# A change to a kernel

A Trainium2 kernel in Tile. Each change is traced through the code before it is run; then its result is given, and at the end why.

## The inputs

From the reference program:

~~~python
D_MODEL = 1024
BATCH = 1
SEQ = 256
DEPTH = 2
BLOCK = 128
NORM_EPS = 1e-6
SWA_WINDOW = 128
SWA_HEADS = 4
SWA_KV_HEADS = 2
SWA_HEAD_DIM = 64
CONV_WIDTH = 256
CONV_K = 3
MLA_HEADS = 4
MLA_Q_RANK = 256
MLA_KV_RANK = 128
MLA_NOPE_DIM = 64
MLA_ROPE_DIM = 32
MLA_V_DIM = 64
ROPE_THETA = 10000.0
SB_HEADS = 4
SB_HEAD_DIM = 64
GROUP_WIDTH = 256
N_GROUPS = 4
D_MIX = GROUP_WIDTH * N_GROUPS
A_Q = SWA_HEADS * SWA_HEAD_DIM
A_KV = SWA_KV_HEADS * SWA_HEAD_DIM
SB_W = SB_HEADS * SB_HEAD_DIM
IN_SIZES = (A_Q, A_KV, A_KV,
            CONV_WIDTH, CONV_WIDTH, CONV_WIDTH,
            MLA_Q_RANK, MLA_KV_RANK, MLA_ROPE_DIM,
            SB_W, SB_W, SB_W,
            D_MIX)
D_IN = int(sum(IN_SIZES))
SPLIT_IDX = [int(v) for v in np.cumsum(IN_SIZES)[:-1]]
N_META = 16
DN_HEADS = 4
DN_DK = 128
DN_DV = 128
DN_KEY = DN_HEADS * DN_DK
DN_VAL = DN_HEADS * DN_DV
CONV_W = 4
CHUNK = 64
SA_HEADS = 8
SA_DH = 64
SA_W = SA_HEADS * SA_DH
IDX_HEADS = 8
IDX_DH = 64
K_MAX = 256
def setup_inputs(seed=0):
    out = dict(first_inputs(seed))
    for name, value in second_inputs(seed + 1).items():
        if name != "x":
            out[name + "_2"] = value
    return out
def setup_inputs(seed=0):
    import zlib
    import numpy as np
    out = dict(_drawn_inputs(seed))
    spreads = {}
    factors = {'attn_sinks': 2.828,
     'conv_b': 4.582,
     'mla_q_norm': 2.947,
     'dn_norm_g_2': 8.0,
     'b_grp_2': 8.0,
     'b_rtr_2': 7.144}
    for name, (base, spread) in spreads.items():
        noise = np.random.default_rng([zlib.crc32(name.encode()), seed]).standard_normal(out[name].shape)
        drawn = base * np.exp(spread * noise) if base else spread * noise
        out[name] = __import__('jax').numpy.asarray(drawn.astype(out[name].dtype))
    for name, factor in factors.items():
        out[name] = (out[name] * factor).astype(out[name].dtype)
    return out
~~~

## The kernel

This version passes the check below. Parts that the changes do not touch are left out, as marked.

~~~python
import numpy as np
import concourse.bass as bass
import concourse.tile as tile
from concourse import mybir
F = mybir.dt.float32
FR = mybir.dt.float32r
BF = mybir.dt.bfloat16
I32 = mybir.dt.int32
AF = mybir.ActivationFunctionType
OP = mybir.AluOpType
AX = mybir.AxisListType
PSUM = bass.MemoryType.PSUM
NEG = -1.0e30
D = 1024
TM1 = 256
CAP = 64
MAIN = 64
EPS = 1e-6
WARM0 = 20
ASIDE = ({0: (), 1: (), 2: ()}, {1: (), 2: (1,)})
EARLY = (0, 0), (1, 1)
FIRSTW = 3
PIECE = 512
WARM2 = 24, 10, 10
WARM1 = 8
GORD = (1, 3, 2, 0)
SEQ = (1, "conv", 3, 2, 0)
# ... lines 28 to 39 left out
    same = (j // 64) == (i // 64)
# ... lines 41 to 66 left out
_C = _consts()
MASKS = ["lt", "causal_neg", "window_neg", "dn_a", "dn_l", "lev1", "lev2", "lev4", "lev8", "lev16", "lev32", "lev1t", "ident"]
FIRST = ["freq", "eps6", "one", "ident"]
# ... lines 70 to 73 left out
NFIRST = sum(_COFF[_k][1] for _k in FIRST)
CONST = np.concatenate([_C[_k] for _k in _COFF], 1)
CMASK = np.concatenate([_C[_k] for _k in MASKS], 1)
# ... lines 77 to 89 left out
TT = ((0, 16), (16, 144), (144, 272))
ALPHA = float((2.0 * 2) ** 0.25)
def _cols(w, idx):
    return w[:, idx].reshape(8, 128, len(idx)).transpose(1, 0, 2).reshape(128, -1)
# ... lines 94 to 142 left out
def host2(inp):
# ... lines 144 to 148 left out
    order = ["iq", "dk", "dq", "dv", "dz", "sk", "sq", "sv"]
# ... lines 150 to 169 left out
    out["w2e"] = f("w2").reshape(2, 32, 2, 128, 1024).transpose(0, 1, 3, 2, 4).reshape(2, 32, 128, 2048)
    return {k: np.ascontiguousarray(v) for k, v in out.items()}
class K:
    def __init__(self, tc, ins, outs):
        self.tc, self.nc, self.ins, self.outs = tc, tc.nc, ins, outs
        self.flip = 0
        self.ring = 4
        self.ring2 = 11
    def c(self, name):
        o, n = _COFF[name]
        return self.cst[:, o:o + n]
    def b(self, name):
        o = MASKS.index(name) * 128
        return self.mask[:, o:o + 128]
    def ps(self, tag="ps"):
        return self.pp.tile([128, 512], F, name=tag, tag=tag, bufs=4)
    def sb(self, pool):
        def make(shape, name, dt=F, tag=None, bufs=1):
            n = int(np.prod(shape[1:])) * (2 if dt == BF else 4) * bufs
            self.rec[tag or name] = max(n, self.rec.get(tag or name, 0))
            return pool.tile(shape, dt, name=name, tag=tag or name, bufs=bufs)
        self.rec = {}
        return make
    def evac(self, out, in_, eng=None):
        nc = self.nc
        if eng is None:
            self.flip ^= 1
            eng = "a" if self.flip else "v"
        if eng == "a":
            nc.scalar.copy(out, in_)
        else:
            nc.vector.tensor_copy(out, in_)
    def setup(self, ctx):
        nc, tc = self.nc, self.tc
        self.cp = ctx.enter_context(tc.tile_pool(name="const", bufs=1))
        self.wp = ctx.enter_context(tc.tile_pool(name="wring", bufs=1))
        self.rp = ctx.enter_context(tc.tile_pool(name="resid", bufs=1))
        x = [self.rp.tile([128, 1024], F, name=f"x{t}", tag=f"h{t + 1}") for t in range(2)]
        self.pp = ctx.enter_context(tc.tile_pool(name="psum", bufs=4, space=PSUM))
        self.cst = self.cp.tile([128, CONST.shape[1]], F, name="cst")
        self.pos_i = self.cp.tile([128, 2], I32, name="pos_i")
        self.vec1 = [self.cp.tile([128, V1N], F, name=f"vec1_{l}") for l in range(2)]
        self.vec2 = [self.cp.tile([128, V2N], F, name=f"vec2_{l}") for l in range(2)]
# ... lines 213 to 218 left out
        self.h0 = self.rp.tile([128, 1024], F, name="h0", tag="h0")
        self.junk = self.cp.tile([128, 512], BF, name="junk")
        self.ident = self.c("ident")
        self.mask = self.cp.tile([128, CMASK.shape[1]], BF, name="mask")
        self.identb, self.causb, self.windb = self.b("ident"), self.b("causal_neg"), self.b("window_neg")
        self.onesb = self.cp.tile([128, 128], BF, name="onesb")
        nc.vector.memset(self.onesb, 1.0)
        self.zerob = self.cp.tile([128, 128], BF, name="zerob")
        nc.vector.memset(self.zerob, 0.0)
        self.mhalf = self.cp.tile([128, 8], F, name="mhalf")
        nc.vector.memset(self.mhalf, -0.5)
        return x
    def warm(self, n):
        p = self.ps().rearrange("p (i c) -> p i c", i=4)
        for i in range(n):
            m = self.nc.tensor.matmul(p, self.zerob, self.zerob[:, None, :].to_broadcast([128, 4, 128]), start=True, stop=True)
            self.tc.keep_in_program_order(m)
    def late(self, raw):
        nc = self.nc
        nc.sync.dma_start(self.cst[:, NFIRST:], self.ins["cst"][:, NFIRST:])
        nc.sync.dma_start(self.vec1[1], self.ins["vec1"][1])
        nc.sync.dma_start(self.h0[:16], self.ins["meta"])
        for l in range(2):
            nc.sync.dma_start(self.vec2[l], self.ins["vec2"][l])
        nc.sync.dma_start(raw, self.ins["cmask"])
        nc.vector.tensor_copy(self.mask, raw)
    def wtile(self, src, cols, k=8):
        w = self.wp.tile([128, 2048], F, name="w", tag="w", bufs=self.ring)
        self.nc.sync.dma_start(w[:, :k * cols], src)
        return w[:, :k * cols].rearrange("p (k c) -> p k c", k=k)
    def wsplit(self, sb, src, cols, k=8, tags=None, aside=0):
        nc = self.nc
        n = k * cols
        w = self.wp.tile([128, 2048], F, name="w", tag="w", bufs=self.ring)
# ... lines 253 to 267 left out
        return v(hi), v(lo)
    def act_set(self, name):
        return self.tc.keep_in_program_order(self.nc.scalar.preload_act_table_set(name)).ins
    def rsqrt(self, out, in_, scale, eps, mul=1.0):
        nc = self.nc
        nc.scalar.activation(out, in_, AF.Ln, bias=self.c(eps)[:in_.shape[0]], scale=scale)
        nc.scalar.activation(out, out, AF.Exp, scale=-0.5)
    def rope_tables1(self, tmp):
        nc = self.nc
        self.cs1 = self.cp.tile([128, 2, 2, 16], F, name="cs1")
# ... lines 278 to 300 left out
    def block1(self, x):
        with self.tc.tile_pool(name="act1", bufs=1, reuse_waits="tile") as ap:
# ... lines 303 to 320 left out
    def sums1(self, sb, x, t):
        ss = sb([128, 2], "ss", bufs=2)
        for hf in range(2):
            self.nc.scalar.activation(sb([128, 512], "junkx", BF, tag="bc"), x[t][:, hf * 512:(hf + 1) * 512], AF.Square,
                                      accum_out=ss[:, hf:hf + 1])
        return ss
    def rs1(self, sb, ss, n=128, eps=EPS):
        nc = self.nc
        b = sb([128, 1], "rsb", bufs=3)[:n]
        nc.vector.tensor_scalar(b, ss[:n, 0:1], 1.0 / D, eps, op0=OP.mult, op1=OP.add)
        rs = sb([128, 1], "rs", bufs=3)[:n]
        nc.scalar.activation(rs, ss[:n, 1:2], AF.Ln, bias=b, scale=1.0 / D)
        nc.scalar.activation(rs, rs, AF.Exp, scale=-0.5)
        return rs
    def scale1(self, sb, x, t, first=False):
        ss = self.sums1(sb, x, t)
        if first:
            rs = sb([128, 1], "rs", bufs=3)
            self.nc.gpsimd.tensor_add(rs, ss[:, 0:1], ss[:, 1:2])
            self.rpow(rs, rs, 1.0 / D, EPS)
        else:
            rs = self.rs1(sb, ss)
        hn = sb([128, 1024], "hn", tag="k4", bufs=4)
        for q in range(2):
            c = slice(q * 512, (q + 1) * 512)
            self.nc.vector.tensor_scalar(hn[:, c], x[t][:, c], rs, None, op0=OP.mult)
        return hn
    def pre1(self, sb, l, t, hn):
# ... lines 349 to 363 left out
    def layer1(self, l, x, sb):
# ... lines 365 to 368 left out
        V = lambda k, i=0: vec[:, V1OFF[k] + i:V1OFF[k] + i + 1]
# ... lines 370 to 390 left out
        def fm(u, half, p=None):
            w = unit(u)
            p = self.ps("mm")[:, :256] if p is None else p
            c = slice(half * 128, half * 128 + 128)
            for j, (a, b) in enumerate(((w[0], hh), (w[0], hl), (w[1], hh))):
                for k in range(8):
                    nc.tensor.matmul(p, a[:, k, c], b[:, k], start=j == 0 and k == 0, stop=j == 2 and k == 7)
            return p
        def tm(u, t, n):
            w = unit(u)
            p = self.ps("mm")[:, :n]
            s = slice(t * 128, (t + 1) * 128)
            for j, (a, b) in enumerate(((hh, w[0]), (hl, w[0]), (hh, w[1]))):
                for k in range(8):
                    nc.tensor.matmul(p, a[:, k, s], b[:, k], start=j == 0 and k == 0, stop=j == 2 and k == 7)
            return p
# ... lines 407 to 450 left out
        def gate(g):
            p = self.ps("mm")
            for i in range(2):
                fm(9 + g, i, p[:, i * 256:(i + 1) * 256])
                if i:
                    self.silu(sg[:, 2 * g:2 * g + 2].rearrange("p i q -> p (i q)"), p, sb([128, 512], "ge"))
                yield
            here.add(("g", g))
# ... lines 459 to 475 left out
        yh, yl = sb([128, 8, 256], "yh", FR), sb([128, 8, 256], "yl", FR)
# ... lines 477 to 491 left out
        def wait(*names):
            while not all(n in here for n in names):
                yield
# ... lines 495 to 515 left out
        def softmax(t, ps, scale, sinks):
            P = (k4("P1") if t else k2("P0")).rearrange("p (h k) -> p h k", h=4)
# ... lines 518 to 520 left out
            nm = sb([128, 4], "nm", bufs=4)
# ... lines 522 to 566 left out
        def attend():
# ... lines 568 to 603 left out
            for i in range(2):
                H = slice(i, 4, 2)
# ... lines 606 to 642 left out
            for hp in range(2):
                H = slice(2 * hp, 2 * hp + 2)
# ... lines 645 to 672 left out
            def c_terms(h):
                r = slice(64 * (h % 2), 64 * (h % 2) + 64)
                return [(qn[r, h // 2], kn[r, h // 2]), (qr[r, h // 2], kr[r])]
# ... lines 676 to 695 left out
            def a_terms(h):
                r = slice(64 * (h // 2), 64 * (h // 2) + 64)
                return [(aq[r, h % 2], ak[r])]
# ... lines 699 to 706 left out
        def norms():
            for g in GORD:
                yield from wait(g, ("g", g))
                finish(g)
                yield
# ... lines 712 to 718 left out
        gm = self.wp.tile([128, 2048], F, name="gm", tag="w", bufs=self.ring) if l else None
# ... lines 720 to 723 left out
        acc = {}
        def out(t, us, groups):
            for g in groups:
                for u in us:
                    hf = u // 2
                    if (t, hf) not in acc:
                        acc[t, hf] = self.ps("mm")
                    o = acc[t, hf][:, (u % 2) * 256:(u % 2 + 1) * 256]
                    w = unit(f"o{u}")
                    s = slice(t * 128, (t + 1) * 128)
                    for j, (a, b) in enumerate(((yh, w[0]), (yl, w[0]), (yh, w[1]))):
                        for k in (2 * g, 2 * g + 1):
                            nc.tensor.matmul(o, a[:, k, s], b[:, k], start=u % 2 == 0 and (g, j, k) == (GORD[0], 0, 2 * g),
                                             stop=u % 2 == 1 and (g, j, k) == (GORD[-1], 2, 2 * g + 1))
        def sums(t, hf, ss):
            p = acc[t, hf]
            nc.scalar.activation(self.junk, p, AF.Square, accum_out=ss[:, hf:hf + 1])
            nc.vector.tensor_mul(mx[t][:, hf * 512:(hf + 1) * 512], p, gpost[:, hf * 512:(hf + 1) * 512])
        def add(t, ss):
            rs = self.rs1(small, ss)
            for hf in range(2):
                c = slice(hf * 512, (hf + 1) * 512)
                nc.vector.scalar_tensor_tensor(x[t][:, c], mx[t][:, c], rs, x[t][:, c], op0=OP.mult, op1=OP.add)
        small = self.small if l else sb
        ssq = [small([128, 2], "ssq", bufs=2) for _ in range(2)]
        for us, groups in (((0, 1), GORD[:2]), ((2, 3), GORD[:2]), ((0, 1), GORD[2:3]), ((2, 3), GORD[2:3]),
                           ((0, 1), GORD[3:]), ((2, 3), GORD[3:])):
# ... lines 751 to 765 left out
        def post():
            sums(1, 0, ssq[1])
            add(1, ssq[1])
        return post
    def silu(self, out, p, e):
        nc = self.nc
        nc.scalar.activation(e, p, AF.Exp, scale=-1.0)
        nc.scalar.activation(e, e, AF.Ln, bias=self.c("one")[:e.shape[0]])
        nc.scalar.activation(e, e, AF.Exp, scale=-1.0)
        nc.vector.tensor_mul(out, e, p)
    def rpow(self, out, in_, scale, eps):
        nc = self.nc
        n = in_.shape[0]
        nc.gpsimd.tensor_scalar(out, in_, scale, eps, op0=OP.mult, op1=OP.add)
        nc.gpsimd.tensor_tensor(out, out, self.mhalf[:n, :in_.shape[1]], op=OP.pow)
    def rows(self, dst, l, name):
        src = self.ins["rows2"]
        off = src.offset + (l * 4 + ROWS2.index(name)) * 1024
        self.nc.scalar.dma_start(dst, bass.AP(tensor=src.tensor, offset=off, ap=[[0, 128], [512, 2], [1, 512]]))
        return [dst[:, 0], dst[:, 1]]
    def turned(self, h, tiles):
        res = {}
        for t in tiles:
            n = TT[t][1] - TT[t][0]
            for q in range(2):
                p = res[t, q] = self.ps()
                for c in range(4):
                    self.nc.tensor.transpose(p[:, c * 128:c * 128 + n], h[t][:n, (4 * q + c) * 128:(4 * q + c + 1) * 128],
                                             self.ident[:n, :n])
        return res
    def transposed(self, dst, h, tiles, lo=None, eng=None, got=None):
        nc = self.nc
        for (t, q), p in (got or self.turned(h, tiles)).items():
            a, b = TT[t]
            v = p.rearrange("p (c n) -> p c n", c=4)[:, :, :b - a]
            o = dst[:, 4 * q:4 * q + 4, a:b]
            if lo is None:
                self.evac(o, v, eng)
            else:
                nc.scalar.copy(o, v)
                nc.vector.tensor_sub(lo[:, 4 * q:4 * q + 4, a:b], v, o.bitcast(F))
    def spreads(self, u, s, n, load=False):
        nc = self.nc
        nm, q = s[:n, 2:3], s[:, 3:5]
        nc.vector.tensor_scalar(nm, s[:n, 0:1], s[:n, 1:2], -1.0 / D, op0=OP.add, op1=OP.mult)
        for hf in range(2):
            nc.scalar.activation(self.junk[:n], u[hf][:n], AF.Square, bias=nm, accum_out=q[:n, hf:hf + 1])
        return nm, self.rs1(self.small, q, n, 1e-5)
    def layernorm(self, items, g, b):
        nc = self.nc
        todo = []
        for out, u, s, n, (nm, rs), aside in items:
            v, o = [x[:n] for x in u], [out[:n, hf * 512:(hf + 1) * 512] for hf in range(2)]
            for hf in aside:
                nb = s[:n, 5:6]
                nc.gpsimd.tensor_mul(nb, nm, rs)
                nc.scalar.activation(v[hf], v[hf], AF.Identity, bias=nb, scale=rs)
                nc.gpsimd.tensor_mul(v[hf], v[hf], g[hf][:n])
                nc.gpsimd.tensor_add(o[hf], v[hf], b[hf][:n])
            todo.append((v, o, n, nm, rs, aside))
        for v, o, n, nm, rs, aside in todo:
            for hf in range(2):
                if hf not in aside:
                    nc.vector.scalar_tensor_tensor(v[hf], v[hf], nm, g[hf][:n], op0=OP.add, op1=OP.mult)
            for hf in range(2):
                if hf not in aside:
                    nc.vector.scalar_tensor_tensor(o[hf], v[hf], rs, b[hf][:n], op0=OP.mult, op1=OP.add)
    def block2(self, l, h):
        from contextlib import ExitStack
        last = l == 1
        with ExitStack() as ctx:
            ap = ctx.enter_context(self.tc.tile_pool(name=f"act2_{l}", bufs=1, reuse_waits="tile"))
            h1 = self.attn2(l, h, ap, last)
        with ExitStack() as ctx:
            ap = ctx.enter_context(self.tc.tile_pool(name=f"moe_{l}", bufs=1, reuse_waits="tile"))
            post = self.moe(l, h1, ap, last)
        post()
        return h1
    def attn2(self, l, h, ap, last):
        nc = self.nc
        sb = self.sb(ap)
        for tag, w, bufs in (("d2", 512, 16), ("d2m", 64, 10), ("s272", 275, 12), ("P", 432, 2), ("PT", 384, 2), ("sv", 1536, 1),
                             ("bias1", 136, 1), ("bias2", 136, 1), ("ki", 272, 1), ("misc", 272, 1), ("sml", 48, 1), ("ex", 36, 1),
                             ("m8", 8, 4), ("whi0", 2048, 1), ("wlo0", 2048, 1), ("hh", 2176, 1),
                             ("yh", 1088, 1), ("oh", 1088, 1), ("ol", 1088, 1), ("qi", 1088, 1), ("whi1", 2048, 1),
                             ("wlo1", 2048, 1), ("hl", 2176, 1), ("zo", 2176, 1), ("skq", 2176, 1), ("qkv", 3264, 1)):
            sb([128, w], tag, bufs=bufs)
        vec = self.vec2[l]
        V = lambda k, i=0, n=1: vec[:, V2OFF[k] + i:V2OFF[k] + i + n]
        self.lg = self.cp.tile([128, 3, 36], F, name="lg", tag="lg", bufs=1)
# ... lines 856 to 879 left out
        def proj(p, name, i):
            w = unit(name, i // 2)
            c = slice((i % 2) * 128, (i % 2) * 128 + (80 if name == "misc" else 128))
            for j, (a, x) in enumerate(((w[0], hh), (w[0], hl), (w[1], hh))):
                for k in range(8):
                    nc.tensor.matmul(p, a[:, k, c], x[:, k], start=j == 0 and k == 0, stop=j == 2 and k == 7)
        def fm(name, i):
            p = self.ps("mm")[:, :272]
            proj(p, name, i)
            return p
# ... lines 890 to 916 left out
        nc.scalar.activation(ga, ga, AF.Exp, scale=-1.0)
# ... lines 918 to 923 left out
        def decays():
            p = self.ps()
            for i, m in enumerate(("tri_in", "blk", "top", "bot")):
                w = self.c(m) if i < 2 else self.c(m).to_broadcast([128, 128])
                if i < 2:
                    nc.tensor.matmul(p[:16, 4 * i:4 * i + 4], w[:16, :16], gg[:16, 0], start=True, stop=True)
                nc.tensor.matmul(p[:, 8 + 8 * i:16 + 8 * i], w, gg[:, 1:3].rearrange("p t h -> p (t h)"), start=True, stop=True)
            nc.vector.tensor_copy(gc[:16, 0].rearrange("p a h -> p (a h)"), p[:16, 0:8])
            nc.vector.tensor_copy(gc[:, 1:3], p[:, 8:24].rearrange("p (a t h) -> p t a h", a=2, t=2))
            nc.scalar.activation(egl, p[:, 24:40].rearrange("p (c t h) -> p t c h", c=2, t=2), AF.Exp)
# ... lines 934 to 938 left out
        def squares(i):
            c = (4, 5, 6, 7, 0, 1, 2, 3)[i]
            sq = s272("sqk")
            nc.scalar.activation(sq, qkv[:, c], AF.Square)
            nc.tensor.matmul(pss[:8, :272], self.c("pick")[:, 7 - c:15 - c], sq, start=i == 0, stop=i == 7)
# ... lines 944 to 969 left out
        q0 = 16 if last else 0
        nq = 272 - q0
        def delta():
# ... lines 973 to 999 left out
            def tile_(t):
# ... lines 1001 to 1012 left out
                E = l4("dE")
# ... lines 1014 to 1016 left out
                DA, DL = l4("DA"), l4("DL")
# ... lines 1018 to 1026 left out
                AT, LT = DA, DL
# ... lines 1028 to 1032 left out
                X, XT = l4("dX"), l4("dXT")
# ... lines 1034 to 1044 left out
                while s <= top:
# ... lines 1046 to 1048 left out
                    M = l4("dM")
                    nc.vector.tensor_mul(M[:n, :, :n], hv(pm, n)[:n], bc(f"lev{s}"))
                    yield
                    if s < top:
# ... lines 1053 to 1057 left out
                        X = X2
# ... lines 1059 to 1063 left out
                    XT = XT2
# ... lines 1065 to 1095 left out
            S = None
            for t, (a, b) in enumerate(TT):
# ... lines 1098 to 1103 left out
                for c in range(2 if t else 1):
# ... lines 1105 to 1114 left out
                    if not (t == 2 and c == 1):
# ... lines 1116 to 1125 left out
                        S = S2
# ... lines 1127 to 1144 left out
        yh = big("yh", "yh", FR)
        oh, ol = big("oh", "oh", FR), big("ol", "ol", FR)
        def select():
            rcos, rsin = self.c("rcos"), self.c("rsin")
            def rope(dst, p):
                raw = s272("raw")
                self.evac(raw, p, "a")
                q = self.ps("mm")
                nc.tensor.matmul(q[:, :272], self.c("swap"), raw, start=True, stop=True)
                t = s272("rt")
                nc.vector.tensor_mul(t, q[:, :272], rsin)
                nc.gpsimd.tensor_mul(raw, raw, rcos)
                nc.vector.tensor_add(dst, raw, t)
# ... lines 1158 to 1223 left out
            OFF = {0: 416, 1: 0, 2: 144}
            def probs(hd):
                hp, r = hd // 2, slice(64 * (hd % 2), 64 * (hd % 2) + 64)
                P = sb([128, 432], "P", bufs=2)
# ... lines 1228 to 1244 left out
            P = probs(0)
            for hd in range(8):
# ... lines 1247 to 1260 left out
                PT = sb([128, 384], "PT", bufs=2)
                PM = s272("PM", 16)
# ... lines 1263 to 1271 left out
                P = nxt
            self.yl = yl
        order = (1, 2) if last else (1, 2, 0)
        acc = {}
        def out(hf, t, parts):
            a, b = TT[t]
            n = b - a
            p = acc[hf, t]
            for part in parts:
                hi, lo = (yh, self.yl) if part else (oh, ol)
                for g in range(2):
                    w = unit("wo", 2 * hf + g)
                    for j, (x, ww) in enumerate(((hi, 0), (lo, 0), (hi, 1))):
                        for k in range(4):
                            nc.tensor.matmul(p[:n, g * 256:(g + 1) * 256], x[:, k, a:b], w[ww][:, 4 * part + k],
                                             start=part == 0 and g == 0 and j == 0 and k == 0,
                                             stop=part == 1 and g == 1 and j == 2 and k == 3)
                        yield
        def early():
            for t in order:
                acc[0, t] = self.ps()
                yield from out(0, t, (0,))
# ... lines 1294 to 1296 left out
        first = run[0]
# ... lines 1298 to 1312 left out
        g1, b1 = self.rows(gb[:, 0:2], l, "ln1_g_2"), self.rows(gb[:, 2:4], l, "ln1_b_2")
# ... lines 1314 to 1316 left out
        def logits(t):
            a, b = TT[t]
            self.transposed(hT, h, [t], eng="a")
            yield
            p = self.ps()
            for k in range(8):
                nc.tensor.matmul(p[:b - a, :36], hT[:, k, a:b], wr[:, k], start=k == 0, stop=k == 7)
            nc.vector.tensor_add(self.lg[:b - a, t], p[:b - a, :36], V("brt", 0, 36)[:b - a])
            yield
        turn = {t: logits(t) for t in order}
        us = {t: sb([128, 6], "lnu_s", bufs=3) for t in order}
        for hf in range(2):
            for t in order:
                n = TT[t][1] - TT[t][0]
                if hf:
                    acc[hf, t] = self.ps("mm")
                for i, _ in enumerate(out(hf, t, (0, 1) if hf else (1,))):
                    if hf and t == 0 and i == 2:
                        next(turn[1])
                p = acc[hf, t]
                c = slice(hf * 512, (hf + 1) * 512)
                nc.vector.scalar_tensor_tensor(u[t][hf][:n], h[t][:n, c], ALPHA, p[:n], op0=OP.mult, op1=OP.add,
                                               accum_out=us[t][:n, hf:hf + 1])
                if hf:
                    self.layernorm([(h[t], u[t], us[t], n, self.spreads(u[t], us[t], n), ())], g1, b1)
        for t in order:
            for _ in turn[t]:
                pass
        return h
    def moe(self, l, h, ap, last):
        nc = self.nc
        sb = self.sb(ap)
        tiles = (1, 2) if last else (0, 1, 2)
        T = len(tiles)
        q0 = 16 if last else 0
        nr = self.ring2
        seq = [0]
        def wunit(src, cols, k):
            u = seq[0]
            seq[0] += 1
            u -= FIRSTW
            if u >= 0 and u % (nr + self.ring) < nr:
                w = sb([128, 2048], f"w2r{u % (nr + self.ring)}")
            else:
                w = self.wp.tile([128, 2048], F, name="w", tag="w", bufs=self.ring)
            self.tc.keep_in_program_order(nc.sync.dma_start(w, src))
            return w.rearrange("p (k c) -> p k c", k=k)
        for i in range(nr):
            sb([128, 2048], f"w2r{i}")
        lg = self.lg[:, 3 - T:]
        part = {}
# ... lines 1368 to 1380 left out
        S = lambda nm, n=None, dt=F: sb([128, T] + ([n] if n else []), nm, dt)
        wide = lambda x, n: x[:, :, None].to_broadcast([128, T, n])
        def first_max(x, n, m, at, hot):
            nc.vector.tensor_reduce(m, x, axis=AX.X, op=OP.max)
            c = S(f"rcand{n}", n)
            nc.vector.tensor_tensor(c, x, m[:, :, None].to_broadcast([128, T, n]), op=OP.is_equal)
            nc.vector.scalar_tensor_tensor(c, c, -64.0, iota(n), op0=OP.mult, op1=OP.add)
            nc.vector.tensor_reduce(at, c, axis=AX.X, op=OP.min)
            nc.vector.tensor_tensor(hot, c, at[:, :, None].to_broadcast([128, T, n]), op=OP.is_equal)
# ... lines 1390 to 1397 left out
        mk, at = S("rmk", 2), S("rat", 2)
# ... lines 1399 to 1433 left out
        nc.vector.scalar_tensor_tensor(code, wide(ga, 2), 8.0, at, op0=OP.mult, op1=OP.add)
        nc.vector.tensor_scalar(code, code, 512.0, 64.0 * 9 * 512 - 1, op0=OP.mult, op1=OP.add)
        rk = S("rrk", 32)
        nc.vector.scalar_tensor_tensor(rk, P4[:, :T], 1.0, sel, op0=OP.add, op1=OP.mult)
        rkm = {t: rk[:, j] for j, t in enumerate(tiles)}
        if not last:
            r2 = sb([48, 32], "rrk2")
            nc.vector.tensor_copy(r2, rk[:48, 0])
            nc.vector.tensor_copy(r2[32:48], rk[:16, 0])
            rkm[0] = r2
        rows = {0: 48, 1: 128, 2: 128}
        order = [t for t in (1, 2, 0) if t in tiles]
        def onehot(g):
            OH = {}
            for t in order:
                n = rows[t]
                OH[t] = sb([n, 4, CAP], f"OH{t}", FR, bufs=2)
                nc.vector.tensor_tensor(OH[t], self.c("i64")[:n, None, :].to_broadcast([n, 4, CAP]),
                                        rkm[t][:n, 4 * g:4 * g + 4, None].to_broadcast([n, 4, CAP]), op=OP.is_equal)
            return OH
        OH0 = onehot(0)
        self.count(sb, P4[:, T])
# ... lines 1456 to 1460 left out
        R = sb([128, 4, 272], "rowsR")
        def spread():
            for r in range(4):
                p = self.ps()
                for j, t in enumerate(tiles):
                    a, b = TT[t]
                    n = b - a
                    src = (code if r < 2 else gate)[:n, j, r % 2:r % 2 + 1]
                    nc.tensor.matmul(p[:, a:b], src.to_broadcast([n, 128]), self.ident[:n, :n], start=j == 0, stop=j == T - 1)
                self.evac(R[:, r, q0:], p[:, q0:272])
        acc = h
        pend = []
        fresh = [True]
        sums = {t: self.small([128, 6], "lns", bufs=3) for t in tiles}
        spread2 = {}
        halves = lambda x: [x[:, :512], x[:, 512:]]
        def flush(final=False):
            for t in order:
                a, b = TT[t]
                n = b - a
                for hf in range(2):
                    p = self.ps()
                    for j, (ot, ys) in enumerate(pend):
                        for m in range(2):
                            nc.tensor.matmul(p, ot[:, a:a + 128], ys[hf][m], start=j == 0 and m == 0,
                                             stop=j == len(pend) - 1 and m == 1)
                    c = slice(hf * 512, (hf + 1) * 512)
                    if fresh[0]:
                        nc.vector.scalar_tensor_tensor(acc[t][:n, c], h[t][:n, c], ALPHA, p[:n], op0=OP.mult, op1=OP.add)
                    else:
                        nc.vector.scalar_tensor_tensor(acc[t][:n, c], acc[t][:n, c], 1.0, p[:n], op0=OP.mult, op1=OP.add,
                                                       accum_out=sums[t][:n, hf:hf + 1])
                if final:
                    spread2[t] = self.spreads(halves(acc[t]), sums[t], n)
            fresh[0] = False
            pend.clear()
        def load13(i):
            return [[wunit(self.ins["w13"][l, 2 * i + s, :, q * 2048:(q + 1) * 2048], 512, 4) for q in range(2)]
                    for s in range(2)]
        def load2(i):
            return [wunit(self.ins["w2e"][l, 2 * i + s], 1024, 2) for s in range(2)]
        for g in range(8):
            OH = onehot(g) if g else OH0
            passes = [(x, OH[t]) for t in order for x in part[t]]
            xg = sb([128, 8, 4 * CAP], "xg", bufs=2)
            for k in range(0, 8, 2):
                p = self.ps()
                for kk in range(2):
                    for i, (x, o) in enumerate(passes):
                        nc.tensor.matmul(p[:, kk * 256:(kk + 1) * 256], x[:, (k + kk) * 128:(k + kk + 1) * 128],
                                         o.rearrange("p e c -> p (e c)"), start=i == 0, stop=i == len(passes) - 1)
                self.evac(xg[:, k:k + 2].rearrange("p k c -> p (k c)"), p)
            def first(pr, hook=None):
                i = 2 * g + pr
                w13 = load13(i)
                ph = self.ps("mm")
                for k in range(8):
                    if k == 4 and hook:
                        hook()
                    for s in range(2):
                        nc.tensor.matmul(ph[64 * s:64 * s + 64], xg[:, k, (2 * pr + s) * CAP:(2 * pr + s + 1) * CAP],
                                         w13[s][k // 4][:, k % 4], start=k == 0, stop=k == 7)
                ident = self.c("slot")[:, i:i + 1]
                ot = sb([128, 272], "ot", FR, bufs=3)
                o1 = sb([128, 272], "o1", bufs=2)
                gs = sb([128, 2], "gs", bufs=2)
                for k in range(2):
                    nc.vector.scalar_tensor_tensor(o1[:, q0:], R[:, k, q0:], ident, R[:, 2 + k, q0:], op0=OP.is_equal,
                                                   op1=OP.mult, accum_out=gs[:, k:k + 1])
                nc.vector.tensor_add(gs[:, 0:1], gs[:, 0:1], gs[:, 1:2])
                nc.vector.tensor_scalar(o1[:, q0:], R[:, 0, q0:], ident, None, op0=OP.is_equal)
                nc.vector.scalar_tensor_tensor(ot[:, q0:272], R[:, 1, q0:], ident, o1[:, q0:], op0=OP.is_equal, op1=OP.add)
                hid = sb([128, 256], "hid", bufs=2)
                nc.scalar.activation(hid, ph[:, :256], AF.Silu)
                nc.vector.scalar_tensor_tensor(hid, hid, gs[:, 0:1], ph[:, 256:], op0=OP.mult, op1=OP.mult)
                return ot, hid
            def turn(hid):
                p = self.ps()
                for f in range(2):
                    nc.tensor.transpose(p[:, f * 128:(f + 1) * 128], hid[:, f * 128:(f + 1) * 128], self.ident)
                hidT = sb([128, 2, 128], "hidT", bufs=2)
                self.evac(hidT.rearrange("p f c -> p (f c)"), p[:, :256], "a")
                return hidT
            def second(pr, ot, hidT, hook=None):
                w2 = load2(2 * g + pr)
                ys = []
                for hf in range(2):
                    if hf and hook:
                        hook()
                    p = self.ps("mm")
                    for f in range(2):
                        for s in range(2):
                            nc.tensor.matmul(p[64 * s:64 * s + 64], hidT[:, f, 64 * s:64 * s + 64],
                                             w2[s][:, f, hf * 512:(hf + 1) * 512], start=f == 0, stop=f == 1)
                    yh = sb([128, 512], "yh", FR, bufs=4)
                    yl = sb([128, 512], "yl", FR, bufs=4)
                    nc.scalar.copy(yh, p)
                    nc.vector.tensor_sub(yl, p, yh.bitcast(F))
                    ys.append((yh, yl))
                pend.append((ot, ys))
            if g == 7:
                self.overflow(l, tiles, sb, rkm, rows, R, part, acc, q0, sums)
            turned = []
            o0, h0 = first(0, spread if g == 0 else None)
            o1, h1 = first(1, lambda: turned.append(turn(h0)))
            second(0, o0, turned[0], lambda: turned.append(turn(h1)))
            if g == 7:
                flush()
            second(1, o1, turned[1])
            if g == 7:
                self.act_set("natural_log_exp_and_others")
                gb = self.wp.tile([128, 2, 1024], F, name="gb", tag="w", bufs=self.ring)
                src = self.ins["rows2"]
                for i in range(2):
                    off = src.offset + (l * 4 + 2 + i) * 1024
                    nc.sync.dma_start(gb[:, i], bass.AP(tensor=src.tensor, offset=off, ap=[[0, 128], [1, 1024]]))
            flush(g == 7)
        def post():
            self.layernorm([(acc[t], halves(acc[t]), sums[t], TT[t][1] - TT[t][0], spread2[t], ASIDE[l][t]) for t in order],
                           halves(gb[:, 0]), halves(gb[:, 1]))
        return post
    def count(self, sb, lengths):
        nc = self.nc
        mxc = sb([128, 1], "mxc")
        nc.vector.tensor_reduce(mxc, lengths, axis=AX.X, op=OP.max)
        self.rounds = (272 - MAIN + CAP - 1) // CAP
        cmp = sb([128, 5], "cmp")
        for r in range(self.rounds):
            nc.vector.tensor_scalar(cmp[:, r:r + 1], mxc, float(MAIN + CAP * r), None, op0=OP.is_gt)
        nr = sb([128, 1], "nr")
        nc.vector.tensor_reduce(nr, cmp[:, :self.rounds], axis=AX.X, op=OP.add)
        self.nri = sb([128, 1], "nri", I32)
        nc.vector.tensor_copy(self.nri, nr)
    def overflow(self, l, tiles, sb, rkm, rows, R, part, acc, q0, sums):
# ... lines 1595 to 1600 left out
        with tc.For_i(0, nrv, 1):
            nc.vector.tensor_scalar(base, base, float(CAP), None, op0=OP.add)
            nc.vector.memset(ef, -1.0)
            with tc.For_i(0, 32, 1) as e:
                w13 = []
                for q in range(2):
                    w = self.wp.tile([128, 2048], F, name="w", tag="w", bufs=self.ring)
                    nc.sync.dma_start(w, self.ins["w13"][l, bass.ds(e, 1), :, q * 2048:(q + 1) * 2048].rearrange("o p c -> p (o c)"))
                    w13.append(w.rearrange("p (k c) -> p k c", k=4))
                nc.vector.tensor_scalar(ef, ef, 1.0, None, op0=OP.add)
                oe = sb([128, 32], "oe")
                nc.vector.tensor_scalar(oe, self.c("i32"), ef, None, op0=OP.is_equal)
                xg = sb([128, 8, CAP], "oxg", tag="yh", bufs=4)
                OH = {}
                for t in tiles:
                    n = rows[t]
                    re = sb([128, 1], "ore", bufs=2)
                    scr = sb([128, 32], "oscr", bufs=2)
                    nc.vector.scalar_tensor_tensor(scr[:n], rkm[t][:n], 1.0, oe[:n], op0=OP.mult, op1=OP.mult, accum_out=re[:n])
                    nc.vector.tensor_sub(re[:n], re[:n], base[:n])
                    OH[t] = sb([n, 4, CAP], f"OH{t}", FR, bufs=2)[:, 0]
                    nc.vector.tensor_scalar(OH[t], self.c("s64")[:n], re[:n], None, op0=OP.is_equal)
                passes = [(x, OH[t]) for t in tiles for x in part[t]]
                for k in range(8):
                    p = self.ps()
                    for i, (x, o) in enumerate(passes):
                        nc.tensor.matmul(p[:, :CAP], x[:, k * 128:(k + 1) * 128], o, start=i == 0, stop=i == len(passes) - 1)
                    self.evac(xg[:, k], p[:, :CAP])
                ident = sb([128, 1], "oid")
                nc.vector.scalar_tensor_tensor(ident, ef, 512.0, base, op0=OP.mult, op1=OP.add)
                nc.vector.tensor_add(ident, ident, self.c("col"))
                ot = sb([128, 272], "ot", FR, bufs=3)
                o1 = sb([128, 272], "o1", bufs=2)
                gs = sb([128, 2], "gs", bufs=2)
                for k in range(2):
                    nc.vector.scalar_tensor_tensor(o1[:64, q0:], R[:64, k, q0:], ident[:64], R[:64, 2 + k, q0:],
                                                   op0=OP.is_equal, op1=OP.mult, accum_out=gs[:64, k:k + 1])
                nc.vector.tensor_add(gs[:64, 0:1], gs[:64, 0:1], gs[:64, 1:2])
                nc.vector.tensor_scalar(o1[:64, q0:], R[:64, 0, q0:], ident[:64], None, op0=OP.is_equal)
                nc.vector.scalar_tensor_tensor(ot[:64, q0:272], R[:64, 1, q0:], ident[:64], o1[:64, q0:], op0=OP.is_equal,
                                               op1=OP.add)
                ph = self.ps("mm")
                for k in range(8):
                    nc.tensor.matmul(ph[:64], xg[:, k], w13[k // 4][:, k % 4], start=k == 0, stop=k == 7)
                hid = sb([128, 256], "hid", bufs=2)
                w = self.wp.tile([128, 2048], F, name="w", tag="w", bufs=self.ring)
# ... lines 1647 to 1655 left out
                for hf in range(2):
# ... lines 1657 to 1659 left out
                    yh = sb([128, 512], "yh", FR, bufs=4)[:64]
# ... lines 1661 to 1663 left out
                    for t in tiles:
# ... lines 1665 to 1670 left out
                        nc.vector.scalar_tensor_tensor(acc[t][:n, c], acc[t][:n, c], 1.0, p2[:n], op0=OP.mult, op1=OP.add,
                                                       accum_out=sums[t][:n, hf:hf + 1])
def program(tc, ins, out):
    from contextlib import ExitStack
    nc = tc.nc
    with ExitStack() as ctx:
        k = K(tc, ins, None)
        x = k.setup(ctx)
        x = k.block1(x)
        h = [k.h0, *x]
        for l in range(2):
            h = k.block2(l, h)
        for t in range(2):
            nc.sync.dma_start(out[t], h[t + 1])
def kernel(**inputs):
    import concourse.bacc as bacc
    from concourse.bass_utils import run_bass_kernel_spmd
    arrays = {**host1(inputs), **host2(inputs)}
    nc = bacc.Bacc("TRN2", target_bir_lowering=False, num_devices=1, dynamic_dma_scratch_size=1024)
    ins = {n: nc.dram_tensor(n, a.shape, mybir.dt.from_np(a.dtype), kind="ExternalInput").ap() for n, a in arrays.items()}
    out = nc.dram_tensor("out", (2, 128, D), F, kind="ExternalOutput").ap()
    with tile.TileContext(nc) as tc:
        program(tc, ins, out)
    r = run_bass_kernel_spmd(nc, [arrays], core_ids=[0])
    return r.results[0]["out"].reshape(1, 256, D)
~~~

## The check

Each version is built for the chip and then run in the instruction-level simulator with its race detector on. The run must end, and the outputs must be finite and agree with the reference within bounds. A version can fail by a data race, a semaphore race, a deadlock, NaN or inf, wrong values, a read of memory that it has not written, or a refusal by the build. The simulator fills memory that was never written with NaN and refuses most reads of bytes that still belong to an earlier tile. Tile gives a tile its slot at its first write; tiles of one tag take their slots in the order in which the code first writes them, while other ready work may be reordered; a deadlock over slots is found when the kernel is built.

## Change 1, to the kernel above

~~~diff
--- before.py
+++ after.py
@@ -17,10 +17,12 @@
 MAIN = 64
 EPS = 1e-6
 WARM0 = 20
-ASIDE = ({0: (), 1: (), 2: ()}, {1: (), 2: (1,)})
-EARLY = (0, 0), (1, 1)
+ASIDE = ({0: (0,), 1: (), 2: ()}, {1: (), 2: ()})
+EARLY = (0, 0), (0, 1)
+RING2 = 12, 13
 FIRSTW = 3
 PIECE = 512
+WARM3 = 16, 16
 WARM2 = 24, 10, 10
 WARM1 = 8
 GORD = (1, 3, 2, 0)
@@ -174,7 +176,6 @@
         self.tc, self.nc, self.ins, self.outs = tc, tc.nc, ins, outs
         self.flip = 0
         self.ring = 4
-        self.ring2 = 11
     def c(self, name):
         o, n = _COFF[name]
         return self.cst[:, o:o + n]
@@ -330,7 +331,7 @@
         nc.vector.tensor_scalar(b, ss[:n, 0:1], 1.0 / D, eps, op0=OP.mult, op1=OP.add)
         rs = sb([128, 1], "rs", bufs=3)[:n]
         nc.scalar.activation(rs, ss[:n, 1:2], AF.Ln, bias=b, scale=1.0 / D)
-        nc.scalar.activation(rs, rs, AF.Exp, scale=-0.5)
+        self.rooted = nc.scalar.activation(rs, rs, AF.Exp, scale=-0.5)
         return rs
     def scale1(self, sb, x, t, first=False):
         ss = self.sums1(sb, x, t)
@@ -804,32 +805,38 @@
             else:
                 nc.scalar.copy(o, v)
                 nc.vector.tensor_sub(lo[:, 4 * q:4 * q + 4, a:b], v, o.bitcast(F))
-    def spreads(self, u, s, n, load=False):
+    def spreads(self, u, s, n, between=None):
         nc = self.nc
         nm, q = s[:n, 2:3], s[:, 3:5]
         nc.vector.tensor_scalar(nm, s[:n, 0:1], s[:n, 1:2], -1.0 / D, op0=OP.add, op1=OP.mult)
         for hf in range(2):
             nc.scalar.activation(self.junk[:n], u[hf][:n], AF.Square, bias=nm, accum_out=q[:n, hf:hf + 1])
+        if between:
+            between(nm)
         return nm, self.rs1(self.small, q, n, 1e-5)
     def layernorm(self, items, g, b):
         nc = self.nc
         todo = []
-        for out, u, s, n, (nm, rs), aside in items:
+        def scale(o, v, n, nm, aside):
+            for hf in range(2):
+                if hf not in aside:
+                    nc.vector.scalar_tensor_tensor(o[hf], v[hf], nm, g[hf][:n], op0=OP.add, op1=OP.mult)
+        for out, u, s, n, spread, aside in items:
             v, o = [x[:n] for x in u], [out[:n, hf * 512:(hf + 1) * 512] for hf in range(2)]
+            nm, rs = spread or self.spreads(u, s, n, lambda nm: scale(o, v, n, nm, aside))
             for hf in aside:
                 nb = s[:n, 5:6]
                 nc.gpsimd.tensor_mul(nb, nm, rs)
                 nc.scalar.activation(v[hf], v[hf], AF.Identity, bias=nb, scale=rs)
                 nc.gpsimd.tensor_mul(v[hf], v[hf], g[hf][:n])
                 nc.gpsimd.tensor_add(o[hf], v[hf], b[hf][:n])
-            todo.append((v, o, n, nm, rs, aside))
-        for v, o, n, nm, rs, aside in todo:
+            todo.append((v, o, n, nm, rs, aside, spread))
+        for v, o, n, nm, rs, aside, spread in todo:
+            if spread:
+                scale(o, v, n, nm, aside)
             for hf in range(2):
                 if hf not in aside:
-                    nc.vector.scalar_tensor_tensor(v[hf], v[hf], nm, g[hf][:n], op0=OP.add, op1=OP.mult)
-            for hf in range(2):
-                if hf not in aside:
-                    nc.vector.scalar_tensor_tensor(o[hf], v[hf], rs, b[hf][:n], op0=OP.mult, op1=OP.add)
+                    self.normed = nc.vector.scalar_tensor_tensor(o[hf], o[hf], rs, b[hf][:n], op0=OP.mult, op1=OP.add)
     def block2(self, l, h):
         from contextlib import ExitStack
         last = l == 1
@@ -1331,17 +1338,19 @@
                 if hf:
                     acc[hf, t] = self.ps("mm")
                 for i, _ in enumerate(out(hf, t, (0, 1) if hf else (1,))):
-                    if hf and t == 0 and i == 2:
+                    if hf and t == order[-1] and i == 2:
                         next(turn[1])
                 p = acc[hf, t]
                 c = slice(hf * 512, (hf + 1) * 512)
                 nc.vector.scalar_tensor_tensor(u[t][hf][:n], h[t][:n, c], ALPHA, p[:n], op0=OP.mult, op1=OP.add,
                                                accum_out=us[t][:n, hf:hf + 1])
                 if hf:
-                    self.layernorm([(h[t], u[t], us[t], n, self.spreads(u[t], us[t], n), ())], g1, b1)
-        for t in order:
-            for _ in turn[t]:
-                pass
+                    self.layernorm([(h[t], u[t], us[t], n, None, ())], g1, b1)
+        with self.tc.issue_after(self.rooted.ins), self.tc.issue_after(self.normed.ins):
+            for t in order:
+                for _ in turn[t]:
+                    pass
+        self.warm(WARM3[l])
         return h
     def moe(self, l, h, ap, last):
         nc = self.nc
@@ -1349,7 +1358,7 @@
         tiles = (1, 2) if last else (0, 1, 2)
         T = len(tiles)
         q0 = 16 if last else 0
-        nr = self.ring2
+        nr = RING2[l]
         seq = [0]
         def wunit(src, cols, k):
             u = seq[0]
@@ -1447,7 +1456,7 @@
             OH = {}
             for t in order:
                 n = rows[t]
-                OH[t] = sb([n, 4, CAP], f"OH{t}", FR, bufs=2)
+                OH[t] = sb([n, 4, CAP], f"OH{t}", FR)
                 nc.vector.tensor_tensor(OH[t], self.c("i64")[:n, None, :].to_broadcast([n, 4, CAP]),
                                         rkm[t][:n, 4 * g:4 * g + 4, None].to_broadcast([n, 4, CAP]), op=OP.is_equal)
             return OH
@@ -1502,7 +1511,7 @@
         for g in range(8):
             OH = onehot(g) if g else OH0
             passes = [(x, OH[t]) for t in order for x in part[t]]
-            xg = sb([128, 8, 4 * CAP], "xg", bufs=2)
+            xg = sb([128, 8, 4 * CAP], "xg")
             for k in range(0, 8, 2):
                 p = self.ps()
                 for kk in range(2):
@@ -1510,19 +1519,19 @@
                         nc.tensor.matmul(p[:, kk * 256:(kk + 1) * 256], x[:, (k + kk) * 128:(k + kk + 1) * 128],
                                          o.rearrange("p e c -> p (e c)"), start=i == 0, stop=i == len(passes) - 1)
                 self.evac(xg[:, k:k + 2].rearrange("p k c -> p (k c)"), p)
-            def first(pr, hook=None):
+            def first(pr, hook=None, at=4):
                 i = 2 * g + pr
                 w13 = load13(i)
                 ph = self.ps("mm")
                 for k in range(8):
-                    if k == 4 and hook:
+                    if k == at and hook:
                         hook()
                     for s in range(2):
                         nc.tensor.matmul(ph[64 * s:64 * s + 64], xg[:, k, (2 * pr + s) * CAP:(2 * pr + s + 1) * CAP],
                                          w13[s][k // 4][:, k % 4], start=k == 0, stop=k == 7)
                 ident = self.c("slot")[:, i:i + 1]
-                ot = sb([128, 272], "ot", FR, bufs=3)
-                o1 = sb([128, 272], "o1", bufs=2)
+                ot = sb([128, 272], "ot", FR, bufs=2)
+                o1 = sb([128, 272], "o1")
                 gs = sb([128, 2], "gs", bufs=2)
                 for k in range(2):
                     nc.vector.scalar_tensor_tensor(o1[:, q0:], R[:, k, q0:], ident, R[:, 2 + k, q0:], op0=OP.is_equal,
@@ -1558,22 +1567,23 @@
                     nc.vector.tensor_sub(yl, p, yh.bitcast(F))
                     ys.append((yh, yl))
                 pend.append((ot, ys))
-            if g == 7:
-                self.overflow(l, tiles, sb, rkm, rows, R, part, acc, q0, sums)
             turned = []
-            o0, h0 = first(0, spread if g == 0 else None)
+            o0, h0 = first(0, spread if g == 0 else None, 7)
             o1, h1 = first(1, lambda: turned.append(turn(h0)))
             second(0, o0, turned[0], lambda: turned.append(turn(h1)))
             if g == 7:
                 flush()
             second(1, o1, turned[1])
             if g == 7:
-                self.act_set("natural_log_exp_and_others")
                 gb = self.wp.tile([128, 2, 1024], F, name="gb", tag="w", bufs=self.ring)
                 src = self.ins["rows2"]
                 for i in range(2):
                     off = src.offset + (l * 4 + 2 + i) * 1024
                     nc.sync.dma_start(gb[:, i], bass.AP(tensor=src.tensor, offset=off, ap=[[0, 128], [1, 1024]]))
+            if g == 7:
+                self.overflow(l, tiles, sb, rkm, rows, R, part, acc, q0, sums)
+                nc.scalar.copy(sb([128, 1], "oid"), pend[-1][1][1][0][:, :1].bitcast(F))
+                self.act_set("natural_log_exp_and_others")
             flush(g == 7)
         def post():
             self.layernorm([(acc[t], halves(acc[t]), sums[t], TT[t][1] - TT[t][0], spread2[t], ASIDE[l][t]) for t in order],
@@ -1610,7 +1620,7 @@
                 nc.vector.tensor_scalar(ef, ef, 1.0, None, op0=OP.add)
                 oe = sb([128, 32], "oe")
                 nc.vector.tensor_scalar(oe, self.c("i32"), ef, None, op0=OP.is_equal)
-                xg = sb([128, 8, CAP], "oxg", tag="yh", bufs=4)
+                xg = sb([128, 8, CAP], "oxg", tag="xg")
                 OH = {}
                 for t in tiles:
                     n = rows[t]
@@ -1618,7 +1628,7 @@
                     scr = sb([128, 32], "oscr", bufs=2)
                     nc.vector.scalar_tensor_tensor(scr[:n], rkm[t][:n], 1.0, oe[:n], op0=OP.mult, op1=OP.mult, accum_out=re[:n])
                     nc.vector.tensor_sub(re[:n], re[:n], base[:n])
-                    OH[t] = sb([n, 4, CAP], f"OH{t}", FR, bufs=2)[:, 0]
+                    OH[t] = sb([n, 4, CAP], f"OH{t}", FR)[:, 0]
                     nc.vector.tensor_scalar(OH[t], self.c("s64")[:n], re[:n], None, op0=OP.is_equal)
                 passes = [(x, OH[t]) for t in tiles for x in part[t]]
                 for k in range(8):
@@ -1629,8 +1639,8 @@
                 ident = sb([128, 1], "oid")
                 nc.vector.scalar_tensor_tensor(ident, ef, 512.0, base, op0=OP.mult, op1=OP.add)
                 nc.vector.tensor_add(ident, ident, self.c("col"))
-                ot = sb([128, 272], "ot", FR, bufs=3)
-                o1 = sb([128, 272], "o1", bufs=2)
+                ot = sb([128, 272], "ot", FR, bufs=2)
+                o1 = sb([128, 272], "o1")
                 gs = sb([128, 2], "gs", bufs=2)
                 for k in range(2):
                     nc.vector.scalar_tensor_tensor(o1[:64, q0:], R[:64, k, q0:], ident[:64], R[:64, 2 + k, q0:],
@@ -1681,7 +1691,8 @@
         for l in range(2):
             h = k.block2(l, h)
         for t in range(2):
-            nc.sync.dma_start(out[t], h[t + 1])
+            for c in (slice(0, 512), slice(512, 1024)):
+                nc.sync.dma_start(out[t, :, c], h[t + 1][:, c])
 def kernel(**inputs):
     import concourse.bacc as bacc
     from concourse.bass_utils import run_bass_kernel_spmd
~~~

### Trace

1. Hunks in order.
 - Constants: `ASIDE`, `EARLY`, `RING2 = 12, 13`, `WARM3`. `self.ring2` goes.
 - `rs1` keeps its last activation in `self.rooted`.
 - `spreads` gets `between`. `layernorm` writes (v+nm)*g into `o` and scales `o` in place, keeping `self.normed`.
 - `attn2`: `next(turn[1])` fires at `t == order[-1]`; the logits loop goes under two `issue_after`; `self.warm(WARM3[l])` uses a "ps" bank.
 - `moe`: `nr` 12 or 13; bufs of OH 2→1, `xg` 2→1, `ot` 3→2, `o1` 2→1; the `spread` hook moves to k=7.
 - `overflow` moves behind `second(1)` and the `gb` load; a one-column `nc.scalar.copy` precedes `act_set`.
 - In `overflow`, `oxg` changes tag "yh" to "xg", with bufs matched. Output DMAs split by column.

2. Names. `self.ring2` was read at `nr = self.ring2`, which is replaced. `spreads` loses `load`; the printed callers pass three positionals or the lambda. `EARLY` is read only in lines left out, so its effect cannot be traced. `self.rooted` and `self.normed` are set by the `layernorm` call at hf=1 in `attn2`, before `issue_after` reads them.

3. Does `layernorm` still compute the same value? Old: v=(v+nm)*g, then o=v*rs+b. New: o=(v+nm)*g, then o=o*rs+b; identical. In `attn2`, v is `u[t]` and o is `h[t]`. Both halves of `h[t]` were consumed by the `ALPHA` additions into `u[t][hf]` before the call, so overwriting `h[t]` loses nothing. The squares read `u[hf]`, and `scale` no longer writes it, so running `scale` between the squares and `rs1` is harmless.

4. In `post`, `halves(acc[t])` makes v and o the same bytes. There `spread` is a non-empty tuple, so `spread or` skips recomputation and `if spread: scale(...)` runs once in place, after squares taken in the final flush. In the other path `spread` is None and `scale` ran inside `between`, again once. The lambda's loop variables are used immediately.

5. `ASIDE` for layer 0 gives t=0 half 0 to GpSimd, n=16: `nb = s[:n, 5:6]` lies in the [128,6] `lns` tile, clear of columns 0–4. All operands are SBUF (`acc`, `gb`), which suits GpSimd; the Trainium skill's PSUM page bars that engine only from PSUM. Half 1 stays on VectorE and touches other columns.

6. Does `next(turn[1])` come too early? Order is (1,2,0) or (1,2). At hf=1 and the last t, tile 1 has already passed through `layernorm`, so `h[1]` is final in program order. `out` with parts (0,1) yields four times, so i==2 occurs. In layer 1 this is new (t==0 never occurred). Could `hT` share a slot with operands of the unfinished `out`? Layer 0 already wrote `hT` at i==2 with g=1 still to run and the same printed tags, and that version passed, so a shared slot, if there is one, did not block that layer. PSUM: `turned` takes two of four "ps" banks; the `acc[0,t]` banks were freed by the hf=0 additions.

7. Can the two `issue_after` edges form a cycle? `rooted` is on ScalarE and `normed` on VectorE, both from the last t. The traced block contains ACT copies into `hT` and VectorE logits additions. Neither `rooted` nor `normed` needs a logit or a copy from that block; the first part of `turn[1]`, run earlier, is outside it. Banks drain: transposes wait for ACT copies, which wait for `rooted` and their own transposes, and the banks of the logits products wait for the VectorE additions behind `normed`. `warm` then takes one "ps" bank, unread, with `zerob` set in `setup`.

8. Space, layer 0: one more 8192-byte slot against 8192 (`xg`) + 3×1024 (OH) + 2×1088 (`ot`, `o1`) = 13440 freed. Layer 1: two slots, 16384, against 8192+2048+2176 = 12416, short by 3968. Layer 1 formerly had the same 11 slots but without t=0: no OH0 (2×1024), no `rrk2` (128), smaller `S` tiles, and no `part[0]`, whose 1024-wide fp32 row is 4096 bytes if sized as its use suggests (allocation lines left out). That is about 6272 spare, above 3968, though one term is inferred.

9. Single buffers. Group g=0: `xg` is filled, then read by `first(0)` and `first(1)`; group 1's fill waits for those matmuls, earlier in PE order. OH(g+1) likewise waits on group g's gather. `ot`: o0 and o1 occupy both slots until `flush` at the group's end; group 1's first `ot` comes after it. `o1` as a tag is finished within each `first`. Middle group 4 repeats this. No later tile is needed to release an earlier one.

10. Group 7 and the moved loop, the riskiest place. After `second(0)`, `flush()` empties `pend`; then `second(1)` leaves one entry alive across the loop: one `ot`, two `yh`, two `yl`.
 - `ot`: 2 slots, one held, loop needs one.
 - "yh": 4 slots, two held, hf loop needs two. Keeping `oxg` here would need a fifth; it is now `tag="xg"`, whose only tile was last read by `first(1)`, and its 512 elements fit in 2048.
 - `yl` in the loop is on a left-out line; if it mirrors `yh`, two remain.
 - "w": 4 slots, `gb` holds one through `post`; the loop takes two `w13` and one `w`, exactly 4.
 - OH: group 7's gather is done, one slot free.

11. Arithmetic order. The loop adds into `acc` with `accum_out=sums`. `fresh[0]` is already False. The final `flush(True)` follows, reads the updated `acc`, writes `sums` last, and only then `spreads` runs. Row sums thus cover the overflow contributions, including the zero-trip case. `R`, `rkm` and `part` are long written, `nri` too.

12. `nc.scalar.copy(sb([128, 1], "oid"), ...)`: `pend[-1][1][1][0]` is half 1's `yh`, [128,512], written on ScalarE by `second(1)`; its fp32 view is read under 128 partitions. "oid" is free after the loop. The subsequent `natural_log_exp_and_others` load precedes the Ln and Exp of `spreads`, and every printed `Silu` comes earlier in the code.

13. `spread` at k=7 still precedes the reads of `R` after the k loop; its banks come from "ps", the open `ph` from "mm". Output halves 0–511 and 512–1023 cover each row once.

14. Weighing. No printed line gives a fault. The riskiest access is the overflow loop running with `gb` and the pending tiles alive; `tag="xg"` and the exact 1+3 use of the four "w" slots close it. Left open are the `EARLY` reader, the layer 1 space term and the hidden `yl` line. The forecast is a pass, with build refusal and slot deadlock as the remaining risks.

Verdict before the run: it passes the check (chance of passing: 80 in 100).

### Result

The version passed the check.

## Why change 1 passed

A near version deadlocked:

~~~text
DeadlockException: Deadlock detected!
Tile oxg_8143 (needed by I-8110, BassTileLoopBlock from kernel.py::1601) is waiting for a slot of tag 'yh' of pool 'moe_0' (bufs=4); only 2 of that tag's slots are held (by yh_8083, yh_8092), but this control-flow block can't start until as many are free as its body uses.
If the tiles on a line above must be live at the same time, raise bufs= for their tag or give some of them another tag.
  line 1692, in kernel: with tile.TileContext(nc) as tc:
~~~

From that version to this one (the hunks that bear on the fault; 11 others are left out):

~~~diff
--- before.py
+++ after.py
@@ -1575,4 +1583,6 @@
             if g == 7:
                 self.overflow(l, tiles, sb, rkm, rows, R, part, acc, q0, sums)
+                nc.scalar.copy(sb([128, 1], "oid"), pend[-1][1][1][0][:, :1].bitcast(F))
+                self.act_set("natural_log_exp_and_others")
             flush(g == 7)
         def post():
@@ -1611,5 +1621,5 @@
                 oe = sb([128, 32], "oe")
                 nc.vector.tensor_scalar(oe, self.c("i32"), ef, None, op0=OP.is_equal)
-                xg = sb([128, 8, CAP], "oxg", tag="yh", bufs=4)
+                xg = sb([128, 8, CAP], "oxg", tag="xg")
                 OH = {}
                 for t in tiles:
~~~

The weak place is the overflow loop, which now runs after `second(1, o1, turned[1])`. The `flush()` before that call emptied `pend`, so one entry is live across the loop, and its `ys` holds two "yh" tiles that the final `flush(g == 7)` has yet to read.

"yh" has `bufs=4`, so two slots are free. The printed loop body allocates `yh` for each `hf`, and in the near version also `oxg` under `tag="yh"`: on the printed lines three allocations against two free slots. That build stopped with `oxg_8143` waiting, "only 2 of that tag's slots are held (by yh_8083, yh_8092)". The holders are likely the two halves of the pending entry.

The rule comes from the message: a control-flow block "can't start until as many are free as its body uses". The final flush that would release them follows the loop.

Here `xg = sb([128, 8, CAP], "oxg", tag="xg")` takes `oxg` out of that count. The "xg" slot is free: group 7's gathered tile is last read by the matmuls of `first(1)`, and 512 elements fit its 2048.

In the kernel before change 1, `oxg` also used "yh", but `overflow` stood before group 7's `first(0)`, when group 6's flush had cleared `pend` and nothing held a "yh" slot.

The trace in hindsight. The forecast was right. Step 10 decided it: two "yh" held, two needed by the `hf` loop, and "Keeping `oxg` here would need a fifth", which the near run confirms. One detail in step 6 is false: the `yield` in `out` stands inside the `j` loop, so parts (0,1) yield twelve times, not four, and at i==2 all of part 1 is still to run as well as g=1 of part 0; i==2 still occurs, so the step's conclusion stands. Recounted: 13440 bytes freed against 8192 in layer 0, 12416 against 16384 in layer 1, short by 3968. Step 8's 6272 spare rests on a guessed row size, step 10's `yl` and "w" counts on left-out overflow lines, and step 2's `EARLY` could not be traced. The pass settles all three for this build and simulation: both layers fit, no slot deadlock arises, and `EARLY` does no visible harm. A chip run was not run.

To carry over. When a runtime loop is moved to where earlier tiles that its body does not use are still awaiting a later read, count for each tag in which they hold slots those slots plus all that the loop body uses, since the block needs its slots free before it starts.
